# A change to a kernel

A Trainium2 kernel in raw Bass. Each change is traced through the code before it is run; then its result is given, and at the end why.

## The inputs

From the reference program:

~~~python
D_MODEL = 1024
BATCH = 1
SEQ = 256
DEPTH = 2
DEC_BATCH = 8
DEC_SEQ = 4
PAST_LEN = 2048
PAGE_SIZE = 128
N_BRANCH = 4
BRANCH_WIDTH = D_MODEL // N_BRANCH
EPS = 1e-6
GLA_HEADS = 4
GLA_HEAD_K = BRANCH_WIDTH // GLA_HEADS // 2
GLA_HEAD_V = BRANCH_WIDTH // GLA_HEADS
GLA_GATE_RANK = 16
GLA_GATE_TAU = 16.0
GLA_CHUNK = 32
MLA_HEADS = 4
MLA_NOPE_DIM = 64
MLA_ROPE_DIM = 32
MLA_V_DIM = BRANCH_WIDTH // MLA_HEADS
MLA_Q_LORA = 256
MLA_KV_LORA = 128
ROPE_THETA = 10000.0
Q_BLOCK = 128
RWKV_HEADS = 4
RWKV_HEAD = BRANCH_WIDTH // RWKV_HEADS
RWKV_DECAY_LORA = 64
RWKV_A_LORA = 64
RWKV_GATE_LORA = 128
RWKV_LN_EPS = 64e-5
MLSTM_HEADS = 4
MLSTM_HEAD_QK = BRANCH_WIDTH // MLSTM_HEADS
MLSTM_HEAD_V = BRANCH_WIDTH // MLSTM_HEADS
MLSTM_CHUNK = 64
MEM_LEN = 256
CA_HEADS = 4
CA_HEAD_DIM = D_MODEL // CA_HEADS
D_FF = 2816
CONV_W = 3
GLA_SIZES = (GLA_HEADS * GLA_HEAD_K, GLA_HEADS * GLA_HEAD_K, GLA_HEADS * GLA_HEAD_V, GLA_GATE_RANK, GLA_HEADS * GLA_HEAD_V)
~~~

The reference program's inputs, by name, type and shape:

~~~text
x_prompt: float32 [1, 256, 1024]
x_sample: float32 [8, 4, 1024]
mem_prompt: float32 [1, 256, 1024]
cache_ckv: float32 [2, 160, 128, 128]
cache_kpe: float32 [2, 160, 128, 32]
page_table: int32 [8, 16]
cache_mem_k: float32 [2, 8, 256, 4, 256]
cache_mem_v: float32 [2, 8, 256, 4, 256]
state_gla: float32 [2, 8, 4, 32, 64]
state_rwkv: float32 [2, 8, 4, 64, 64]
state_rwkv_shift: float32 [2, 8, 1024]
state_mlstm_c: float32 [2, 8, 4, 64, 64]
state_mlstm_n: float32 [2, 8, 4, 64]
state_mlstm_m: float32 [2, 8, 4]
state_conv: float32 [2, 8, 2, 2816]
norm_pre_mix: float32 [2, 1024]
norm_post_mix: float32 [2, 1024]
norm_pre_ca: float32 [2, 1024]
norm_post_ca: float32 [2, 1024]
norm_pre_ffn: float32 [2, 1024]
norm_post_ffn: float32 [2, 1024]
w_in: float32 [2, 1024, 7352]
gla_w_gate2: float32 [2, 16, 128]
gla_b_gate: float32 [2, 128]
gla_norm: float32 [2, 64]
mla_norm_q: float32 [2, 256]
mla_norm_kv: float32 [2, 128]
mla_w_uq: float32 [2, 256, 384]
mla_w_uk: float32 [2, 4, 128, 64]
mla_w_uv: float32 [2, 4, 128, 64]
rwkv_mu: float32 [2, 1024]
rwkv_w0: float32 [2, 256]
rwkv_w2: float32 [2, 64, 256]
rwkv_a0: float32 [2, 256]
rwkv_a2: float32 [2, 64, 256]
rwkv_g2: float32 [2, 128, 256]
rwkv_k_k: float32 [2, 256]
rwkv_k_a: float32 [2, 256]
rwkv_r_k: float32 [2, 4, 64]
rwkv_ln_w: float32 [2, 256]
rwkv_ln_b: float32 [2, 256]
mlstm_i_bias: float32 [2, 4]
mlstm_f_bias: float32 [2, 4]
mlstm_norm: float32 [2, 256]
w_branch: float32 [2, 4, 256, 1024]
w_out: float32 [2, 1024, 1024]
ca_norm_mem: float32 [2, 1024]
ca_w_q: float32 [2, 1024, 1024]
ca_w_k: float32 [2, 1024, 1024]
ca_w_v: float32 [2, 1024, 1024]
ca_w_o: float32 [2, 1024, 1024]
ffn_w_up: float32 [2, 1024, 5632]
ffn_conv_w: float32 [2, 3, 2816]
ffn_conv_b: float32 [2, 2816]
ffn_w_down: float32 [2, 2816, 1024]
~~~

## The kernel

This version passes the check below. Parts that the changes do not touch are left out, as marked.

~~~python
from contextlib import ExitStack
import numpy as np
import concourse.bass as bass
from concourse import mybir
F32 = mybir.dt.float32
I32 = mybir.dt.int32
ALU = mybir.AluOpType
ACT = mybir.ActivationFunctionType
AX = mybir.AxisListType
P = 128
D = 1024
KD = D // P
L = 2
TP, NB, TS = 256, 8, 4
NS = NB * TS
N = TP + NS
# ... lines 17 to 23 left out
CH = 64
NCH = TP // CH
# ... lines 26 to 75 left out
def plan():
    tiles, at = [], 0
    def add(stage, index, n, reader, hold=False):
        nonlocal at
        tiles.append((stage, index, at, n, reader))
        if not hold:
            at += n
    for j in IN_ORDER[:IN_FIRST]:
        add("in", j, KD, "dve" if j in IN_ORDER[:EARLY] else "act")
    for i in range(3):
        add("in_tok", i, 4 * KD, "act", hold=i < 2)
    for j in IN_ORDER[IN_FIRST:]:
        add("late", j, KD, "act")
    at += (-at) % SLOT
    for stage, d, n in MIXING:
        add(stage, (d, n), *((KD, "act") if stage == "gate" else (2, "dve")))
    for j in range(KD):
        add("mem_k", j, KD, "act")
    for stage in ("mem_v0", "out", "mem_v1", "ca_q", "ca_o"):
        if stage in ("mem_v0", "mem_v1"):
            add(stage, 0, 4 * KD, "act", hold=True)
            add(stage, 1, 4 * KD, "act")
        else:
            for j in range(KD):
                add(stage, j, KD, "dve" if stage == "ca_q" and j < EARLY else "act")
    for stage, j in FFN:
        add(stage, j, KD, "act" if stage == "ffn_a" and j >= 2 else "dve")
    for j in range(KD):
        add("down", j, KF, "act")
# ... lines 105 to 121 left out
BANK = [bank_of(g) for g in range(len(TILES))]
# ... lines 123 to 149 left out
    "mla_scalar": ("mla_sq", "mla_r", "mla_qlc", "mla_done"),
    "mla_vector": ("mla_cq", "mla_norm", "mla_qn", "mla_qs", "mla_own_max"),
    "mlstm_tensor": ("ml_f", "ml_turned", "ml_num", "ml_ds", "ml_mean", "ml_ss"),
    "mlstm_scalar": ("ml_log", "ml_exp", "ml_sq", "ml_r"),
    "mlstm_vector": ("ml_abs", "ml_rows", "ml_gw", "ml_k", "ml_em", "ml_dc", "ml_h", "ml_c", "ml_state", "ml_done"),
    "rwkv_tensor": ("rw_lora", "rw_kks", "rw_gated", "rw_bonus", "rw_ut", "rw_mean", "rw_ss"),
    "rwkv_scalar": ("rw_tw", "rw_sig", "rw_inv", "rw_exp", "rw_tl", "rw_utok", "rw_yc", "rw_sq", "rw_r"),
    "rwkv_vector": ("rw_pm", "rw_kk", "rw_clamped", "rw_cum", "rw_bp", "rw_bo", "rw_vec", "rw_utc", "rw_state", "rw_c", "rw_done"),
}
SERIES = {stage: series for series, stages in STAGES.items() for stage in stages}
TIMES = {series: {"norm_squares": KD, "norm_applied": KD, "norm_gained": KD, "norm_early": KD - 1}.get(series, 1)
         for series in STAGES}
PLACE = {stage: k * TIMES[series] for series, stages in STAGES.items() for k, stage in enumerate(stages)}
EACH = {series: len(stages) * TIMES[series] for series, stages in STAGES.items()}
for _n, _names in (
        (1, "halo first_scaled ca_ot"),
        (5, "gate_made"),
        (2, "ca_max ca_o ca_oc ca_p ca_pn ca_pt ca_ptc ca_s conv_halo mla_max mla_ol mla_olc mla_p mla_pn mla_pt mla_ptc mla_s"),
# ... lines 168 to 177 stand in the diff
        (22, "conv conv_state gelu"),
        (32, "load_ml stores_mem"),
        (48, "stores_rw"),
        (64, "stores"),
        (80, "stores_ml")):
    EACH.update(dict.fromkeys(_names.split(), _n))
EACH.update({"gemm_done": len(TILES), "bank_read_act": READER.count("act"), "bank_read_dve": READER.count("dve")})
EACH.update({f"slot_full{k}": 16 * len(range(k, NSLOT, RING)) for k in range(RING)})
EACH.update({f"ca_full{k}": 16 * len(range(k, 2 * NB, MEM_SLOTS)) for k in range(MEM_SLOTS)})
POOL_PAGES = (0, 0, 0, 12, 8, 8, 8, 8)
EACH.update({f"kv_full{b}": 16 * (PAGES - POOL_PAGES[b]) for b in range(NB)})
EACH.update({f"kv_full_pool{b}": 16 * POOL_PAGES[b] for b in range(NB)})
def program(nc, t_in, t_out):
    with ExitStack() as ctx:
        def sb(name, shape, dt=F32):
            return ctx.enter_context(nc.sbuf_tensor(name, shape, dt))
        sems = {}
        def S(name):
            name = SERIES.get(name, name)
            if name not in sems:
                sems[name] = ctx.enter_context(nc.semaphore(name))
            return sems[name]
        now = [0]
        def at(name, n=1):
            return S(name), n + PLACE.get(name, 0) + now[0] * EACH[SERIES.get(name, name)]
        def before(name, n=1):
# ... lines 204 to 222 left out
        ps = ctx.enter_context(nc.psum_tensor("banks", [P, 8, 512], F32))
# ... lines 224 to 257 left out
        S_BANK = (4, 5, 0, 1)
# ... lines 259 to 351 left out
        r_tok, w0 = carve(w0, 4, 256)
        r_pairs, r_x, r_off = [], [], []
        for i in range(2):
            a, w0 = carve(w0, 6, 4, CH)
            r_pairs.append(a)
            a, w0 = carve(w0, 4, CH)
            r_x.append(a)
            a, w0 = carve(w0, 4, CH)
            r_off.append(a)
        r_bv, w0 = carve(w0, 256)
        r_gt, w0 = carve(w0, 2, P)
        r_u, w0 = carve(w0, 256)
        r_st, w0 = carve(w0, 2, 64)
        r_s0, w0 = carve(w0, 2, NB * 64)
        r_uv = prf[:, 0:1024].rearrange("p (h n) -> p h n", h=2)
        r_tok2, w0 = carve(w0, 4, 256)
        r_bv2, w0 = carve(w0, 256)
        r_gt2, w0 = carve(w0, 2, P)
        assert l_end <= w0
        r_sh, w0 = carve(w0, 8, 1 + NB)
        r_pairs, r_x, r_off = r_pairs + r_pairs[:1], r_x + r_x[:1], r_off + r_off[:1]
        r_tt, r_tm, r_at, r_bt, r_rb, r_rkm = ([a[:, k, :, :] for a in r_pairs] for k in range(6))
        r_tok, r_bv, r_gt = (r_tok, r_tok2, r_tok), (r_bv, r_bv2, r_bv), (r_gt, r_gt2, r_gt)
# ... lines 375 to 382 stand in the diff
            return (4 * i + odd, kind * 2 * CH) if kind < 4 else (2 + odd, 0)
        RW_LEVELS = [(j, i) for j in range(1, 6) for i in range(2)] + [(1, 2)]
        RW_LAST = (8, 9, 10)
        mixed_rows = RE[:, :, :].rearrange("p a b -> p (a b)")[:, 0:KD * N].rearrange("p (a b) -> p a b", a=KD)
        vtf = VT[:, :, :].rearrange("p a b -> p (a b)")
        def gate_place(k):
            if k < 4:
                return (O[:, 4, :], O[:, 5, :], PR[:, MIX1, :], PR[:, SPARE, :])[k]
            return vtf[:, (k - 4) % 5 * N:((k - 4) % 5 + 1) * N]
        c_mem, w0 = carve(0, KD, MEM)
        c_mkt, w0 = carve(w0, KD, MEM)
        c_mv, w0 = carve(w0, 2, D)
        c_rs = c_mv[:, 0, 0:MEM]
        c_kv = []
        for i in range(4):
            a, w0 = carve(w0, 2 * D)
            c_kv.append(a)
        c_kv += [prf[:, i * 2 * D:(i + 1) * 2 * D] for i in range(2)]
# ... lines 401 to 429 left out
        def chunks(ap):
            return ap[:, 0:TP].rearrange("p (c t) -> p c t", t=CH)
# ... lines 432 to 460 left out
        with nc.Block() as block:
            @block.sync
            def _(sp):
# ... lines 464 to 466 left out
                for layer in range(L):
# ... lines 468 to 487 left out
                    second, third = page_numbers(sp, 2, (0, 1, 2)), page_numbers(sp, 3, (3,))
                    sp.wait_ge(*at("gemm_done", slot_done(N_IN - 4)))
                    cache(sp, layer, 2, second)
# ... lines 491 to 511 left out
            def _(pool):
                dma(pool, "load_shift", r_hs[:, :, :], dram(0, "shift"))
                added = 0
                for layer in range(L):
                    now[0] = layer
                    def fold(norm):
                        nonlocal added
                        pool.wait_ge(*at(norm + "_sq", 1))
                        for k in range(1, KD):
                            pool.wait_ge(*at(norm + "_sq", k + 1))
                            ins = nc.gpsimd.tensor_tensor(SQ[:, 0, :], SQ[:, 0, :], SQ[:, k, :], ALU.add)
# ... lines 523 to 572 left out
                    dma(pool, "stores_rw", dram(layer, "rwkv_p", t_out), r_st[:, :, :])
# ... lines 574 to 600 left out
            def _(pe):
                for layer in range(L):
                    now[0] = layer
                    mm = nc.tensor.matmul
                    def add(out, lhs, rhs):
                        return mm(out, lhs, rhs, start=False, stop=True, skip_group_check=True)
                    def put(out, lhs, rhs):
                        return mm(out, lhs, rhs, start=True, stop=True, skip_group_check=True)
# ... lines 609 to 612 left out
                    def fence(ins):
                        fences[0] += 1
                        ins.then_inc(S("rows_free"), 1)
                        pe.wait_ge(*at("rows_free", fences[0]))
# ... lines 617 to 623 left out
                    def fill(blocks):
                        for i in range(filled[0], filled[0] + blocks):
# ... lines 626 to 629 left out
                            last = mm(ps[:, BANK[g], 0:N], block_of(t[2] + k), H[:, k, :], start=k == 0, stop=k == KD - 1)
# ... lines 631 to 633 left out
                    def gemm(g, rhs, lhs=None, width=N, normed=None):
                        stage, _, first, n, _ = TILES[g]
                        bank_free(g)
                        bank = BANK[g]
                        if lhs is None:
                            for k in range(n):
# ... lines 640 to 642 left out
                                last = mm(ps[:, bank, 0:width], block_of(first + k), rhs(k), start=k == 0, stop=k == n - 1)
                        else:
                            for k in range(n // 4):
# ... lines 646 to 649 left out
                                last = mm(ps[0:a.shape[1], bank, :], a, four, start=k == 0, stop=k == n // 4 - 1)
# ... lines 651 to 658 left out
                    def mix(until):
                        for g, t, k in mixture[mixed[0]:until]:
                            d, n = t[1]
                            if k == 0:
                                bank_free(g)
                                if t[0] == "up" and d == 0 and n >= 2:
                                    pe.wait_ge(*at("ml_done" if n == 3 else "rw_done"))
                            slot_here(t[2] + k)
                            last = mm(ps[:, BANK[g], 0:N], block_of(t[2] + k), H[:, k, :] if t[0] == "gate" else O[:, 2 * n + k, :],
                                      start=k == 0, stop=k == t[3] - 1)
                            if k == t[3] - 1:
                                last.then_inc(S("gemm_done"), 1)
                        mixed[0] = until
                    def sum_squares(name, ks=range(KD), sq=SQ, bank=7):
                        for k in ks:
                            pe.wait_ge(*at(name + "_sq", k + 1))
                            last = mm(ps[:, bank, 0:sq.shape[2]], C("ones"), sq[:, k, :], start=k == 0, stop=k == KD - 1)
                            if k == KD - 1:
                                last.then_inc(S(name + "_ss"), 1)
                    def projection(stage, rhs, norm):
# ... lines 679 to 681 left out
                        mm(ps[:, 7, 0:N], C("ones"), SQ[:, 0, :], start=True, stop=False)
                        pe.wait_ge(*at(norm + "_sq", KD))
                        mm(ps[:, 7, 0:N], C("ones"), SQ[:, KD - 1, :], start=False, stop=True).then_inc(S(norm + "_ss"), 1)
                    def early(tiles, norm):
                        for g, t in tiles:
                            bank_free(g)
                        def part(g, t, k):
                            slot_here(t[2] + k)
                            return mm(ps[:, BANK[g], 0:N], block_of(t[2] + k), H[:, k, :], start=k == 0, stop=k == KD - 1)
# ... lines 691 to 718 left out
                    for k in range(KD):
                        slot_here(t[2] + 4 * k)
                        for j in range(4):
                            last = mm(ps[NS * j:NS * j + NS, BANK[g], 0:P], H[:, k, TP:N], block_of(t[2] + 4 * k + j),
# ... lines 723 to 729 left out
                    for i, (c0, n) in enumerate(TT):
                        for h in range(4):
                            r = slice(32 * h, 32 * h + 32)
# ... lines 733 to 736 left out
                    for odd in range(2):
                        b0 = 64 * odd
                        for h in range(4):
                            r = slice(32 * h, 32 * h + 32)
# ... lines 741 to 743 left out
                        if not odd:
                            fence(last)
                    for h in range(4):
                        r = slice(32 * h, 32 * h + 32)
# ... lines 748 to 752 left out
                    o_heads = [(h, slice(32 * h, 32 * h + 32), ps[64 * (h % 2):64 * (h % 2) + 64, h // 2, :]) for h in range(4)]
                    for i, (c0, n) in enumerate(TT):
                        for h, r, out in o_heads:
                            last = mm(out[:, c0:c0 + n], VT[0:n, i, h * 64:(h + 1) * 64], g_att[0:n, i, h * n:(h + 1) * n],
                                      start=i == 0, stop=True, skip_group_check=True)
                    fence(last)
                    for c in range(1, NCH):
                        for h, r, out in o_heads:
                            last = add(out[:, c * CH:(c + 1) * CH], g_st[r, c, :], g_q[r, c * CH:(c + 1) * CH])
                    for b in range(NB):
                        j = TP + b * TS
                        for h, r, out in o_heads:
                            last = add(out[:, j:j + TS], g_s0[r, b, :], g_q[r, j:j + TS])
                    last.then_inc(S("gla_o"), 1)
                    pe.wait_ge(*at("mla_sq"))
                    mm(ps[:, 4, 0:N], C("ones"), m_sq[:, 0, :], start=True, stop=False)
                    mm(ps[:, 4, 0:N], C("ones"), m_sq[:, 1, :], start=False, stop=True)
# ... lines 770 to 776 left out
                    for j in range(4):
                        for k in range(2):
                            last = mm(ps[:, 2 + j, 0:N], M("uq", k * 512 + j * P, k * 512 + (j + 1) * P), m_cqn[:, k, :],
# ... lines 780 to 793 left out
                    for qt in range(2):
                        nk = (qt + 1) * P
                        q = slice(qt * P, (qt + 1) * P)
                        for odd in range(2):
                            if odd:
                                fence(last)
                            two = [(h, slice(32 * h, 32 * h + 32), ps[:, 2 * qt + h // 2, 256 * odd:256 * odd + nk])
                                   for h in (odd, 2 + odd)]
                            for h, r, out in two:
                                put(out, m_ql[:, h, q], m_ck[:, 0:nk])
                            for h, r, out in two:
                                last = add(out, m_qp[r, q], m_kp[r, 0:nk])
                        last.then_inc(S("mla_s"), 1)
                    fill(16)
                    for qt in range(2):
# ... lines 809 to 815 left out
                        for h in range(4):
                            for b in range(qt + 1):
                                last = mm(ps[:, qt, h * P:(h + 1) * P], m_cktok[:, b, :], m_pt[:, b, h, :],
# ... lines 819 to 823 left out
                    for b in range(NB):
                        g, f = b // 2, b % 2
                        add(ps[0:NS, 2, NS * g:NS * g + NS], m_qz[:, g, 32 * f:32 * f + 32], m_ck[:, TP:N])
                    for b in range(NB):
                        g, f = b // 2, b % 2
                        last = add(ps[0:NS, 2, NS * g:NS * g + NS], m_qpz[0:32, g, P * f:P * f + 32], m_kp[0:32, TP:N])
                    last.then_inc(S("mla_own"), 1)
                    def scores(b):
                        g, f = b // 2, b % 2
                        bank = S_BANK[g]
# ... lines 834 to 838 left out
                        out = [ps[32 * j:32 * j + 32, bank, :].rearrange("p (i k) -> p i k", i=4) for j in range(4)]
                        for j in range(4):
                            mm(out[j], m_qz[:, g, 32 * f:32 * f + 32], turned(b, j), start=f == 0, stop=True, skip_group_check=True)
                        for k in range(0, P, 32):
                            for j in range(4):
                                last = add(out[j][:, :, k:k + 32], m_qpz[:, g, P * f + k:P * f + k + 32], rotary(b, j))
# ... lines 845 to 860 left out
                    def values(g):
                        pe.wait_ge(*at("mla_pts", g + 1))
                        put(ps[:, 2, 384:385], C("sum_own", P), m_sums[:, 0:1])
                        add(ps[:, 2, 384:385], C("sum_own", P), m_sums[:, 1:2])
                        for b in (2 * g, 2 * g + 1):
                            c = P + P * (b % 2)
                            for i in range(4):
                                for j in range(4):
                                    r = slice(32 * j, 32 * j + 32)
                                    mm(ps[r, 2, c:c + P], m_pts[:, i, r], latents(b, j)[:, i, :],
                                       start=i == 0 and b % 2 == 0, stop=True, skip_group_check=True)
                            last = add(ps[0:NS, 2, c:c + P], m_pot[:, 0:NS], m_cktok[0:NS, 2, :])
# ... lines 873 to 902 left out
                    mix(3)
                    maxima(2)
                    mix(5)
                    maxima_back(2)
                    mix(6)
# ... lines 908 to 910 left out
                    mix(8)
# ... lines 912 to 914 left out
                    mix(9)
                    outputs(2)
                    mix(12)
                    shares(3)
                    mix(14)
                    values(3)
                    mix(15)
# ... lines 922 to 927 left out
                    mix(16)
# ... lines 929 to 944 left out
                    mix(20)
                    pe.wait_ge(*at("ml_k"))
                    for hp in range(2):
                        if hp:
                            pe.wait_ge(*at("ml_em"))
                        for h in (2 * hp, 2 * hp + 1):
# ... lines 951 to 953 left out
                            add(bias[:, 256:416], ident, C("bias_m", 416)[:, 256:416])
                            add(bias[:, 0:256], sel, l_nm[0:4, 0:TP])
                            add(bias[:, 256:416], sel, l_nm[0:4, P:N]).then_inc(S("ml_b"), 1)
                        if hp:
                            mix(24)
# ... lines 959 to 967 left out
                        mix(22 + 4 * hp)
                    pe.wait_ge(*at("ml_w", 4))
                    halves = [(h, slice(64 * (h % 2), 64 * (h % 2) + 64), h // 2) for h in range(4)]
                    def lhs(den, h, i, n):
                        return C("ones", 64, n) if den else VT[0:n, i, 256 + h * 64:256 + (h + 1) * 64]
                    sums = [(den, h, r, hp, ps[r, 3 * hp if den else 4 + hp, :]) for den in range(2) for h, r, hp in halves]
# ... lines 974 to 977 left out
                    for den, h, r, hp, out in sums:
                        add(out[:, P:TP], lhs(den, h, 1, P), l_w[:, h, 256:384])
                    for den, h, r, hp, out in sums:
                        put(out[:, TP:N], lhs(den, h, 2, NS), l_w[0:NS, h, 384:416])
                    for b in range(NB):
                        for den, h, r, hp, out in sums[:4]:
                            add(out[:, TP + b * TS:TP + (b + 1) * TS], l_c0[r, hp, b * 64:(b + 1) * 64],
                                l_qw[r, hp, b * TS:(b + 1) * TS])
                    for den, h, r, hp, out in sums[4:]:
                        last = add(out[:, TP:N], C("ones", 64, 64, r.start), l_nq[r, hp, :])
                    last.then_inc(S("ml_num"), 1)
                    pe.wait_ge(*at("ml_em"))
                    for h, r, hp in halves:
                        s = slice(64 * hp, 64 * hp + NS)
                        put(ps[r, 1 + hp, :], l_kw[s, 2, h * 64:(h + 1) * 64], l_vb[s, h % 2, :])
                    mix(28)
                    pe.wait_ge(*at("ml_dc"))
                    for i in range(2):
                        for h, r, hp in halves:
                            hc = slice(h * 64, (h + 1) * 64)
                            mm(ps[r, 3, hp * 64:(hp + 1) * 64], l_kw[:, i, hc], VT[:, i, 256 + h * 64:256 + (h + 1) * 64],
                               start=i == 0 and hp == 0, stop=True, skip_group_check=True)
                    for i in range(2):
                        for h, r, hp in halves:
                            add(ps[r, 3, P + hp:P + hp + 1], l_kw[:, i, h * 64:(h + 1) * 64], C("ones", 1))
                    for h, r, hp in halves:
                        last = add(ps[r, 3, 136 + hp * NB:136 + (hp + 1) * NB], l_kw[0:NS, 2, h * 64:(h + 1) * 64],
                                   C("batch", NB, NS))
                    last.then_inc(S("ml_ds"), 1)
                    mix(36)
# ... lines 1008 to 1011 left out
                    mix(46)
# ... lines 1013 to 1016 left out
                    mix(56)
                    pe.wait_ge(*at("rw_tw"))
                    pe.wait_ge(*at("ml_state"))
                    for hp in range(2):
                        c = slice(hp * P, (hp + 1) * P)
# ... lines 1022 to 1029 left out
                    mix(66)
# ... lines 1031 to 1034 left out
                    mix(74)
# ... lines 1036 to 1039 left out
                    mix(82)
                    pe.wait_ge(*at("rw_vec"))
                    def rw_pairs(i):
                        c0, n = TT[i]
                        t = slice(c0, c0 + n)
                        if i == 2:
                            pe.wait_ge(*at("rw_st", 4))
                            pe.wait_ge(*at("rw_uc", 4))
                        m = min(n, CH)
                        if i == 1:
                            pe.wait_ge(*at("rw_tokc", 2))
                        for kind, (a, b) in enumerate(((r_al, r_be), (r_be, r_al), (r_rkd, r_al), (r_be, r_rd), (r_rkd, r_rd))):
                            if kind == 4 and i == 1:
                                pe.wait_ge(*at("rw_pairm", 1))
                            for hp in range(2):
                                for p0 in range(0, n, m):
                                    tc = slice(c0 + p0, c0 + p0 + m)
                                    for h, r, _ in halves[2 * hp:2 * hp + 2]:
                                        j, c = rw_place(i, kind, h % 2)
# ... lines 1059 to 1066 stand in the diff
                                    last = turn(ps[0:n, RW_TOKENS[i][two], c:c + P], src[:, hp, t])
                            last.then_inc(S("rw_tok"), 1)
                    def chunks_of(i):
                        return [slice(0, NS)] if i == 2 else [slice(0, CH), slice(CH, P)]
                    def crossed(s):
                        return slice(CH - s.start, P - s.start)
                    def rw_x(level):
                        for j, i in RW_LEVELS[level:level + 2]:
                            pe.wait_ge(*at("rw_off", level + 1 + i))
                        if level:
                            pe.wait_ge(*at("rw_tm", level))
                        for h in range(4):
                            for s in chunks_of(0):
                                for i, out in ((0, s), (1, crossed(s))):
                                    last = put(ps[out, RW_BANKS[i][0], h * CH:(h + 1) * CH], r_off[i][s, h, :], r_tm[i][s, h, :])
                                    if h == 3 and s.start:
                                        last.then_inc(S("rw_x"), 1)
                    def rw_y(level):
                        j, i = RW_LEVELS[level]
                        pe.wait_ge(*at("rw_xc", level + 1))
                        if level > 1:
                            pe.wait_ge(*at("rw_t", level - 1))
                        for h in range(4):
                            c = slice(h * CH, (h + 1) * CH)
                            for s in chunks_of(i):
                                put(ps[s, RW_BANKS[i][1], c], r_x[i][s, h, :], r_tt[i][s, h, :])
                                last = put(ps[crossed(s), i, c], r_tt[i][s, h, :], r_x[i][s, h, :])
                        last.then_inc(S("rw_y"), 1)
                    def rw_y_last(level):
                        pe.wait_ge(*at("rw_xc", level + 2))
                        pe.wait_ge(*at("rw_t", level))
                        for h in range(4):
                            for s in chunks_of(0):
                                for i, out in ((0, s), (1, crossed(s))):
                                    last = put(ps[out, RW_BANKS[i][1], h * CH:(h + 1) * CH], r_x[i][s, h, :], r_tt[i][s, h, :])
                                    if h == 3 and s.start:
# ... lines 1103 to 1108 stand in the diff
                    def rw_y_samples():
                        pe.wait_ge(*at("rw_xc", 11))
                        for h in range(4):
                            last = put(ps[0:NS, RW_BANKS[2][1], h * NS:(h + 1) * NS], r_x[2][0:NS, h, 0:NS], r_tt[2][0:NS, h, 0:NS])
# ... lines 1113 to 1165 stand in the diff
                            hc = slice(h * 64, (h + 1) * 64)
                            put(ps[r, 1, hp * 64:(hp + 1) * 64], tok[s, 1, hc], r_u[s, hc])
                            last = add(ps[r, 1, hp * 64:(hp + 1) * 64], tok[s, 2, hc], tok[s, 3, hc])
                        for h, r, hp in halves:
                            hc = slice(h * 64, (h + 1) * 64)
                            put(ps[r, 4 + hp, cc], r_u[s, hc], r_rb[i][s, h, :])
                            last = add(ps[r, 4 + hp, cc], tok[s, 3, hc], r_rkm[i][s, h, :])
                        if c:
                            fence(last)
# ... lines 1175 to 1188 stand in the diff
                    pe.wait_ge(*at("rw_bgc", 3))
                    pe.wait_ge(*at("load_rw", 16))
                    for h, r, hp in halves:
                        hc = slice(h * 64, (h + 1) * 64)
                        add(ps[r, 4 + hp, N:N + NS], r_bv[2][0:NS, hc], r_tt[2][0:NS, h, 0:NS])
                    for b in range(NB):
                        if b == 4:
                            mix(160)
                        for h, r, hp in halves:
                            both = ps[r, 4 + hp, TP:N + NS].rearrange("p (k b t) -> p k b t", k=2, b=NB)[:, :, b, :]
                            last = add(both, r_s0[r, hp, b * 64:(b + 1) * 64], r_rg[r, hp, b, :, :])
                    last.then_inc(S("rw_u"), 1)
                    mix(164)
                    pe.wait_ge(*at("rw_uc", 5))
                    for hp in range(2):
                        last = turn(ps[0:NS, 1, hp * P:(hp + 1) * P], r_x[2][:, hp, 0:NS])
                    last.then_inc(S("rw_ut"), 1)
                    mix(168)
                    pe.wait_ge(*at("rw_utc"))
                    for h, r, hp in halves:
                        add(ps[r, 4 + hp, TP:N], r_u[0:NS, h * 64:(h + 1) * 64], r_rb[2][0:NS, h, 0:NS])
                    for h, r, hp in halves:
                        add(ps[r, 4 + hp, TP:N], r_tok[2][0:NS, 3, h * 64:(h + 1) * 64], r_rkm[2][0:NS, h, 0:NS])
                    mix(170)
                    pe.wait_ge(*at("rw_tl"))
                    for h, r, hp in halves:
                        s = slice(64 * hp, 64 * hp + 64)
                        last = put(ps[r, 2 + hp, :], r_tok[2][s, 1, h % 2 * 64:h % 2 * 64 + 64], r_uv[s, h % 2, :])
                    last.then_inc(S("rw_ds"), 1)
                    mix(172)
# ... lines 1219 to 1222 left out
                    mix(176)
# ... lines 1224 to 1227 left out
                    mix(next(i for i, (g, t, k) in enumerate(mixture) if t[:2] == ("up", MIX[MEM_SUMS_AT + 1])))
                    sum_squares("mem", sq=c_mkt, bank=4)
                    mix(len(mixture))
# ... lines 1231 to 1246 left out
                    def mem_scores(g):
                        for b in (2 * g, 2 * g + 1):
                            mem_here(b)
                            k_t = c_kv[b % MEM_SLOTS].rearrange("p (a s) -> p a s", a=KD)
                            for h in range(4):
                                for j in range(2):
                                    last = mm(ps[32 * h:32 * h + 32, 4 + g, b % 2 * MEM:(b % 2 + 1) * MEM], O[:, 2 * h + j, TP:N],
# ... lines 1254 to 1264 left out
                    for qt in range(2):
                        q = slice(qt * P, (qt + 1) * P)
                        for h in range(4):
                            for j in range(2):
                                last = mm(ps[:, 2 * qt + h // 2, h % 2 * MEM:(h % 2 + 1) * MEM], O[:, 2 * h + j, q],
# ... lines 1270 to 1282 left out
                    for qt in range(2):
                        pe.wait_ge(*at("ca_ptc", qt + 1))
                        for h in range(4):
                            for j in range(2):
                                d = 2 * h + j
                                for b in range(2):
                                    last = mm(ps[:, 4 * (1 - qt) + d // 4, d % 4 * P:(d % 4 + 1) * P], c_mv[:, b, d * P:(d + 1) * P],
# ... lines 1290 to 1293 left out
                    for b in range(NB):
# ... lines 1295 to 1298 left out
                        for s in range(2):
                            for h in range(4):
                                r = slice(32 * h, 32 * h + 32)
                                last = mm(ps[r, 2, 0:256], c_pts[:, b, s, r], v_b[:, s, 256 * h:256 * h + 256],
# ... lines 1303 to 1317 left out
            def _(act):
# ... lines 1319 to 1322 left out
                for layer in range(L):
# ... lines 1324 to 1326 left out
                    def copy(out, in_, signal=None):
                        step(A(out, in_, ACT.Copy), signal)
                    def wait(name, n=1):
                        act.wait_ge(*at(name, n))
                    def tile_ready(g):
                        wait("gemm_done", g + 1)
                    def rms(name, rs=RS, bank=7):
                        wait(name + "_ss")
                        step(A(rs, ps[:, bank, 0:rs.shape[1]], ACT.Ln, bias=eps, scale=1.0 / D))
# ... lines 1336 to 1460 left out
                    def gate_out(later=False):
                        k, (g, t) = next(gates)
                        if k >= 4:
                            wait("ml_ds")
                        if k >= 9:
                            wait("bank_read_dve", READ_NO[tiles_of("up")[k - 5][0]])
                        tile_ready(g)
                        step(A(gate_place(k), ps[:, BANK[g], 0:N], ACT.Copy if later else ACT.Sigmoid), "bank_read_act")
                        return gate_place(k)
                    raw_gates = [gate_out(later=True), gate_out(later=True)]
# ... lines 1471 to 1482 left out
                    gate_out()
                    gate_out()
                    tables(LOG_EXP)
                    raw_gates = [gate_out(later=True)]
# ... lines 1487 to 1497 left out
                    gate_out()
# ... lines 1499 to 1502 left out
                    raw_gates = [gate_out(later=True)]
# ... lines 1504 to 1510 left out
                    raw_gates.append(gate_out(later=True))
                    tables(SIGMOID)
                    gates_made(*raw_gates)
                    gate_out()
                    def rw_tokens(i):
                        n = TT[i][1]
                        for k, j in enumerate(RW_TOKENS[i]):
                            wait("rw_tok", 2 * i + k + 1)
                            copy(r_tok[i][0:n, 2 * k:2 * k + 2, :], ps[0:n, j, :].rearrange("p (a b) -> p a b", a=2), "rw_tokc")
                    def rw_level(level):
                        j, i = RW_LEVELS[level]
                        n, m = TT[i][1], min(TT[i][1], CH)
                        wait("rw_x", level + 1)
                        src = ps[:, RW_BANKS[i][0], 0:4 * m].rearrange("p (h s) -> p h s", h=4)
                        if i == 1:
                            copy(r_x[1][0:CH, :, :], src[CH:P])
                            copy(r_x[1][CH:P, :, :], src[0:CH], "rw_xc")
                        else:
                            copy(r_x[i][0:n, :, 0:m], src[0:n], "rw_xc")
                    def rw_bv_gt(i):
# ... lines 1531 to 1557 stand in the diff
                    gate_out()
                    for j in range(1, 4):
# ... lines 1560 to 1572 stand in the diff
                    wait("rw_c")
                    step(A(r_t, r_a, ACT.Square), "rw_sq")
                    tables(LOG_EXP)
                    wait("rw_ss")
                    step(A(r_s, ps[:, 4:6, 0:N], ACT.Ln, bias=eps_r, scale=1.0 / 64))
                    step(A(r_s, r_s, ACT.Exp, scale=-0.5), "rw_r")
                    tables(SIGMOID)
                    for k in range(18, len(MIX)):
                        gate_out()
                        if 0 <= k - MEM_SQUARES_AT < KD // 2:
                            if k == MEM_SQUARES_AT:
                                wait("load_mem", 16)
                            squares("mem", c_mem, c_mem, c_mkt, ks=range(2 * (k - MEM_SQUARES_AT), 2 * (k - MEM_SQUARES_AT) + 2))
                        if k == MEM_SCALED_AT:
                            tables(LOG_EXP)
                            rms("mem", c_rs, 4)
                            tables(SIGMOID)
                    tables(LOG_EXP)
# ... lines 1591 to 1656 left out
            def _(dve):
                step = Steps(dve, "dve_step")
                for layer in range(L):
                    now[0] = layer
                    v = nc.vector
                    def wait(name, n=1):
                        dve.wait_ge(*at(name, n))
# ... lines 1664 to 1672 left out
                    def copy(out, in_, signal=None):
                        step(v.tensor_copy(out, in_), signal)
                    def fill(out, value, signal=None):
                        step(v.memset(out, value), signal)
                    MUL, ADD, SUB, MAX, MIN = ALU.mult, ALU.add, ALU.subtract, ALU.max, ALU.min
# ... lines 1678 to 1717 left out
                    tt(chunks(g_t2), bc(chunks(g_cum)[:, :, CH - 1:CH], [P, NCH, CH]), chunks(g_cum), SUB)
# ... lines 1719 to 1739 left out
                    for c in range(1, NCH):
                        e = (c + 1) * CH - 1
# ... lines 1742 to 1958 left out
                    for hp in range(2):
                        a, b = r_cse[:, hp, :], r_cs[:, hp, :]
                        tt(chunks(a), bc(chunks(b)[:, :, CH - 1:CH], [P, NCH, CH]), chunks(b), SUB)
# ... lines 1962 to 1979 left out
                    def sizes(i):
                        return TT[i][1], min(TT[i][1], CH)
                    def mask(i, name, heads, j=0):
                        n, m = sizes(i)
                        o = CON[name] + j * CH
# ... lines 1985 to 1991 left out
                    def rw_masks(i):
# ... lines 1993 to 2003 left out
                        tt(tile_of(r_tt, i), tile_of(r_at, i), mask(i, "level_c", 4), MUL)
# ... lines 2005 to 2012 left out
                    def rw_turned_adds(level):
                        j, i = RW_LEVELS[level]
                        wait("rw_y", level + 1)
                        for to, of in ((0, CH), (CH, 0)):
                            half = r_tm[i][to:to + CH, :, :]
                            tt(half, half, by_head(ps[of:of + CH, i, 0:4 * CH], CH), ADD, "rw_tm" if to else None)
                    def rw_adds(level):
# ... lines 2020 to 2023 left out
                        if level == 9:
                            for to, of in ((0, CH), (CH, 0)):
                                half = r_tt[i][to:to + CH, :, :]
                                tt(half, half, by_head(src[of:of + CH], m), ADD, "rw_t" if to else None)
                        else:
                            tt(tile_of(r_tt, i), tile_of(r_tt, i), by_head(src[0:n], m), ADD, "rw_t")
# ... lines 2030 to 2046 left out
                    for c in range(NCH):
                        e = (c + 1) * CH - 1
                        wait("rw_ds", c + 1)
                        for hp in range(2):
                            src = ps[:, 1, hp * 64:(hp + 1) * 64]
                            sig = "rw_st" if hp else None
                            if c:
                                stt(r_st[:, hp, :], r_st[:, hp, :], r_dec[:, hp, e:e + 1], src, MUL, ADD, sig)
                            else:
                                copy(r_st[:, hp, :], src, sig)
# ... lines 2057 to 2062 left out
                    wait("rw_tokc", 6)
                    for hp in range(2):
                        spread(r_uv, 64 * hp + NS, r_tok[2][0:NS, 3, hp * P:(hp + 1) * P])
                    up_out()
                    wait("rw_utok")
                    for hp in range(2):
                        spread(r_uv, 64 * hp, r_u[0:NS, hp * P:(hp + 1) * P], "rw_utc" if hp else None)
                    up_out()
                    wait("rw_ds", 5)
# ... lines 2072 to 2091 left out
                    def mem_maxima(g):
                        b2 = slice(2 * g, 2 * g + 2)
# ... lines 2094 to 2096 left out
                    def mem_shares(g):
                        b2 = slice(2 * g, 2 * g + 2)
# ... lines 2099 to 2103 left out
                    def mem_turned(g):
                        b2 = slice(2 * g, 2 * g + 2)
# ... lines 2106 to 2111 left out
                    for qt in range(2):
                        wait("ca_s", qt + 1)
                        q = slice(4 * qt, 4 * qt + 4)
                        step(v.tensor_reduce(c_mx[:, q], ps[:, 2 * qt:2 * qt + 2, :].rearrange("p a (b s) -> p (a b) s", b=2), AX.X, MAX))
                        ts(c_nm[:, q], c_mx[:, q], -SCALE_CA, None, MUL, signal="ca_max")
                    for qt in range(2):
                        wait("ca_p", qt + 1)
                        q = slice(4 * qt, 4 * qt + 4)
# ... lines 2120 to 2174 left out
def constants():
    c = np.zeros((P, NCON), np.float32)
    def put(name, a):
        c[:a.shape[0], CON[name]:CON[name] + a.shape[1]] = a
# ... lines 2179 to 2183 left out
    same, r4, c4 = row // CH == col // CH, row[:NS], col[:, :NS]
# ... lines 2185 to 2187 left out
    tok, key = row % CH, np.arange(CH)[None, :]
# ... lines 2189 to 2208 left out
        at = CON["sel_p"] + h // 2 * P + h % 2 * 64
# ... lines 2210 to 2217 left out
    first = np.r_[np.arange(TP) % CH == 0, np.arange(NS) % TS == 0]
# ... lines 2219 to 2257 left out
def kernel(**inputs):
# ... lines 2259 to 2310 left out
    two = lambda t: np.ascontiguousarray(t.reshape(L, NB, 2, P, 64).transpose(0, 3, 2, 1, 4).reshape(L, P, 2, NB * 64))
    a["rwkv"] = two(i["state_rwkv"].transpose(0, 1, 2, 4, 3))
    a["shift"] = np.ascontiguousarray(i["state_rwkv_shift"].reshape(L, NB, 8, P).transpose(0, 3, 2, 1))
    a["ml_c"] = two(i["state_mlstm_c"])
# ... lines 2315 to 2328 left out
    two = lambda t: t.reshape(L, 2, 64, 2, -1, 64).transpose(0, 4, 3, 1, 2, 5).reshape(L, -1, 4, 64, 64)
# ... lines 2330 to 2332 left out
    mm = tok(o["ml_m_ps"])
    return (y[:TP].reshape(1, TP, D), y[TP:].reshape(NB, TS, D),
# ... lines 2335 to 2339 left out
            two(o["rwkv_p"]).transpose(0, 1, 2, 4, 3), two(o["rwkv_s"]).transpose(0, 1, 2, 4, 3),
            shift[:, :1], shift[:, 1:],
            two(o["ml_c_p"]), two(o["ml_c_s"]),
            rows(o["ml_n_p"].reshape(L, P, 2, 1)), rows(o["ml_n_s"]),
            mm[:, :1], mm[:, 1:], conv[:, :1], conv[:, 1:])
~~~

## The check

Each version is built for the chip and then run in the instruction-level simulator with its race detector on. The run must end, and the outputs must be finite and agree with the reference within bounds. A version can fail by a data race, a semaphore race, a deadlock, NaN or inf, wrong values, a read of memory that it has not written, or a refusal by the build. The simulator fills memory that was never written with NaN and refuses most reads of bytes that still belong to an earlier tile.

## Change 1, to the kernel above

~~~diff
--- before.py
+++ after.py
@@ -168,10 +168,12 @@
         (3, "rw_bg rw_bgc rw_pair rw_pairm"),
         (4, "ca_max_s ca_p_s ca_pn_s ca_pt_s ca_pts ml_b ml_e ml_s ml_w mla_max_s mla_maxt mla_nm mla_ols mla_os mla_ot mla_p_s mla_pt_s "
             "mla_pts mla_top mla_topt rw_st"),
-        (5, "rw_ds rw_u rw_uc"),
+        (4, "rw_u"),
+        (16, "rw_u0"),
+        (5, "rw_ds rw_uc"),
         (6, "rw_tok rw_tokc"),
         (8, "ca_o_s ca_ss_s mixed mla_pv page_scores"),
-        (12, "rows_free"),
+        (10, "rows_free"),
         (8, "rw_tm"),
         (11, "rw_off rw_t rw_x rw_xc rw_y"),
         (16, "load_conv load_gla load_m0 load_mat load_mem load_rw load_shift stores_conv"),
@@ -375,8 +377,8 @@
         r_rkd, r_rd, r_dec = r_csx, r_cse, r_rh
         r_rg = r_gt[2].rearrange("p a b -> p (a b)")[:, 0:2 * NB * 2 * TS].rearrange("p (h b k t) -> p h b k t", h=2, b=NB, k=2)
         RW_BANKS = ((4, 5), (2, 3), (1, 2))
-        RW_BG = ((4, 5), (2, 3), (0, 1))
-        RW_TOKENS = ((4, 5), (0, 1), (0, 0))
+        RW_BG = ((4, (5, 0)), (2, (3, 1)), (0, (1,)))
+        RW_TOKENS = ((4, 5), (0, 1), (0, 1))
         def rw_place(i, kind, odd):
             if i == 2:
                 return 2 + odd, kind * 2 * NS
@@ -1059,8 +1061,6 @@
                                         last = put(ps[p0:p0 + m, j, c + hp * m:c + (hp + 1) * m], a[r, hp, tc], b[r, hp, tc])
                         last.then_inc(S("rw_pair"), 1)
                         for two, sources in enumerate(((r_al, r_kk), (r_cs, SQ[:, 4:6, :]))):
-                            if i == 2 and two:
-                                pe.wait_ge(*at("rw_tokc", 5))
                             for kind, src in enumerate(sources):
                                 for hp in range(2):
                                     c = kind * 256 + hp * P
@@ -1103,6 +1103,7 @@
                                         last.then_inc(S("rw_y"), 1)
                     def rw_x_samples():
                         pe.wait_ge(*at("rw_off", 11))
+                        pe.wait_ge(*at("rw_tokc", 6))
                         for h in range(4):
                             last = put(ps[0:NS, RW_BANKS[2][0], h * NS:(h + 1) * NS], r_off[2][0:NS, h, 0:NS], r_tm[2][0:NS, h, 0:NS])
                         last.then_inc(S("rw_x"), 1)
@@ -1113,53 +1114,55 @@
                         last.then_inc(S("rw_y"), 1)
                     def rw_bg(i):
                         n, m, (bv, gt) = TT[i][1], min(TT[i][1], CH), RW_BG[i]
-                        for s in chunks_of(i):
-                            if s.start:
-                                fence(last)
-                            for h, r, hp in halves:
+                        for h, r, hp in halves:
+                            for bank, s in zip(gt, chunks_of(i)):
                                 c = hp * n + s.start
-                                last = put(ps[r, gt, c:c + m], r_tok[i][s, 0, h * 64:(h + 1) * 64], r_tt[i][s, h, 0:m])
+                                put(ps[r, bank, c:c + m], r_tok[i][s, 0, h * 64:(h + 1) * 64], r_tt[i][s, h, 0:m])
                         for h in range(4):
                             hc = slice(h * 64, (h + 1) * 64)
                             for s in chunks_of(i):
                                 last = put(ps[s, bv, hc], r_bt[i][s, h, 0:m], r_tok[i][s, 3, hc])
                         last.then_inc(S("rw_bg"), 1)
                     rw_pairs(0)
-                    mix(92)
+                    mix(88)
                     rw_pairs(1)
-                    mix(102)
+                    mix(98)
                     pe.wait_ge(*at("rw_tokc", 4))
                     for level in range(0, 10, 2):
                         rw_x(level)
-                        mix(104 + 2 * level)
+                        mix(100 + 5 * level // 2)
                         if level in RW_LAST:
                             rw_y_last(level)
                         else:
                             rw_y(level)
                             rw_y(level + 1)
-                        mix(106 + 2 * level)
+                        mix(min(103 + 5 * level // 2, 122))
                     pe.wait_ge(*at("rw_t", 10))
                     rw_bg(0)
                     rw_bg(1)
-                    mix(124)
+                    mix(126)
+                    for i in range(2):
+                        pe.wait_ge(*at("rw_bgc", i + 1))
+                        for h in range(4):
+                            for s in chunks_of(i):
+                                mm(ps[s, 0, i * 256 + h * 64:i * 256 + (h + 1) * 64], r_tt[i][s, h, :], r_bv[i][s, h * 64:(h + 1) * 64],
+                                   start=i == 0 and h == 0, stop=True, skip_group_check=True).then_inc(S("rw_u0"), 1)
                     for c in range(NCH):
                         i = c // 2
                         s = slice(64 * (c % 2), 64 * (c % 2) + 64)
                         cc = slice(c * CH, (c + 1) * CH)
-                        pe.wait_ge(*at("rw_bgc", i + 1))
                         if c:
                             pe.wait_ge(*at("rw_st", c))
-                        for h, r, hp in halves:
-                            hc = slice(h * 64, (h + 1) * 64)
-                            last = mm(ps[s, 0, hc], r_tt[i][s, h, :], r_bv[i][s, hc], start=h == 0, stop=c == 0,
-                                      skip_group_check=True)
                         for odd in ((c % 2, 1 - c % 2) if c else ()):
                             if odd != c % 2:
                                 fence(last)
+                            else:
+                                pe.wait_ge(*at("rw_u0", 16))
                             for h, r, hp in halves[odd::2]:
-                                last = add(ps[s, 0, h * 64:(h + 1) * 64], r_gt[i][r, hp, s], r_st[r, hp, :])
-                        last.then_inc(S("rw_u"), 1)
-                        mix(126 + 4 * c)
+                                last = add(ps[s, 0, i * 256 + h * 64:i * 256 + (h + 1) * 64], r_gt[i][r, hp, s], r_st[r, hp, :])
+                        if c:
+                            last.then_inc(S("rw_u"), 1)
+                        mix(128 + 4 * c)
                         pe.wait_ge(*at("rw_uc", c + 1))
                         tok = r_tok[i]
                         for h, r, hp in halves:
@@ -1175,14 +1178,13 @@
                             for h, r, hp in halves:
                                 last = add(ps[r, 4 + hp, cc], r_st[r, hp, :], r_rd[r, hp, cc])
                         last.then_inc(S("rw_ds"), 1)
-                        mix(128 + 4 * c)
+                        mix(130 + 4 * c)
                     rw_pairs(2)
                     mix(148)
                     rw_x_samples()
                     mix(150)
                     rw_y_samples()
                     mix(152)
-                    pe.wait_ge(*at("rw_tokc", 6))
                     pe.wait_ge(*at("rw_t", 11))
                     rw_bg(2)
                     mix(158)
@@ -1531,27 +1533,32 @@
                         n, (bv, gt) = TT[i][1], RW_BG[i]
                         wait("rw_bg", i + 1)
                         copy(r_bv[i][0:n, :], ps[0:n, bv, 0:256])
+                        gt, second = gt[0], gt[-1]
                         if i == 2:
                             for hp in range(2):
                                 copy(r_rg[:, hp, :, 0, :], smp(r_rd[:, hp, :]))
                                 copy(r_rg[:, hp, :, 1, :], per_batch(ps[:, gt, hp * NS:(hp + 1) * NS], TS), "rw_bgc" if hp else None)
                         else:
-                            copy(r_gt[i][:, :, 0:n], ps[:, gt, 0:2 * n].rearrange("p (a b) -> p a b", a=2), "rw_bgc")
+                            for s, bank in zip((slice(0, CH), slice(CH, P)), (gt, second)):
+                                copy(r_gt[i][:, :, s], ps[:, bank, 0:2 * n].rearrange("p (a b) -> p a b", a=2)[:, :, s],
+                                     "rw_bgc" if s.start else None)
                     rw_tokens(0)
-                    gate_out()
                     rw_tokens(1)
                     gate_out()
                     for level in range(10):
                         rw_level(level)
-                        if level == 5:
+                        if level in (1, 5):
                             gate_out()
                     gate_out()
                     rw_bv_gt(0)
                     rw_bv_gt(1)
                     for c in range(NCH):
                         s = slice(64 * (c % 2), 64 * (c % 2) + 64)
-                        wait("rw_u", c + 1)
-                        copy(r_u[s, :], ps[s, 0, 0:256], "rw_uc")
+                        if c:
+                            wait("rw_u", c)
+                        else:
+                            wait("rw_u0", 16)
+                        copy(r_u[s, :], ps[s, 0, c // 2 * 256:c // 2 * 256 + 256], "rw_uc")
                         if c == 2:
                             gate_out()
                     rw_tokens(2)
@@ -1560,13 +1567,13 @@
                         copy(r_tok[2][NS * j:NS * j + NS, 1, 0:P], r_tok[2][0:NS, 1 + j % 2, j // 2 * P:(j // 2 + 1) * P],
                              "rw_tl" if j == 3 else None)
                     rw_level(10)
+                    gate_out()
                     rw_bv_gt(2)
+                    wait("rw_u", 4)
+                    copy(r_x[2][:, 0:2, 0:NS], ps[:, 4:6, N:N + NS], "rw_uc")
                     gate_out()
-                    wait("rw_u", 5)
-                    copy(r_x[2][:, 0:2, 0:NS], ps[:, 4:6, N:N + NS], "rw_uc")
                     wait("rw_ut")
                     copy(r_u[0:NS, :], ps[0:NS, 1, 0:256], "rw_utok")
-                    gate_out()
                     wait("rw_ds", 5)
                     copy(r_a, ps[:, 4:6, 0:N], "rw_yc")
                     gate_out()
~~~

### Trace

1. The hunks, in order.
 - EACH: `rw_u` 5→4, new `rw_u0` 16, `rows_free` 12→10.
 - Banks: `RW_BG` gets two gate banks per prefill tile, (5,0) and (3,1). `RW_TOKENS[2]` becomes (0,1).
 - `rw_pairs`: the wait on `rw_tokc` 5 goes. `rw_x_samples` gains a wait on `rw_tokc` 6.
 - `rw_bg`: the fence goes and the chunks go to separate banks. Mix limits move.
 - The `r_tt`×`r_bv` products leave the chunk loop for 16 early matmuls in bank 0, columns `i*256`.
 - PE tail: mix 130+4c; the late `rw_tokc` 6 wait goes.
 - ACT: two gate copies, new `rw_u`/`rw_u0` waits, moved `gate_out` calls.

2. Semaphore totals. Fences before RWKV: one for `if not odd`, one after the first `o_heads` loop, two in the `mla_s` loop, making 4. The chunk loop fences once for `odd != c % 2` and once for `if c`, for c=1..3, making 6. The total is 10. The old 12 had two more, from `rw_bg(0)` and `rw_bg(1)`. `rw_u`: c=1,2,3 and the sample total give 4; ACT waits for 1,2,3 and then 4. `rw_u0`: 2 tiles × 4 heads × 2 chunks = 16. In layer 1 the waits ask for 32, reached only by all increments. `rw_uc`: four chunk copies and one sample copy, 5. Counts agree.

3. Can the unfenced gate products collide? With `zip(gt, chunks_of(i))`, tile 0 sends s=0:64 (row tile 0) to bank 5 and s=64:128 (row tile 64) to bank 0; tile 1 uses banks 3 and 1. The Trainium skill's PSUM page forbids different row tiles writing one bank × quadrant at once. Each gate bank here sees one row tile. The bv products in bank 4 or 2 have row tile s and output partitions s, so their quadrants differ. For i=2 there is one chunk and one bank, `(1,)`. No collision.

4. Are banks 0 and 1 free when `rw_bg` writes them? Their last users are the turned products of `rw_y`, levels 0 to 7, read by `rw_turned_adds`, which signals `rw_tm`. `rw_x(8)` waits for `rw_tm` 8. Banks 4 and 2 are covered by `rw_xc` 10 in `rw_y_last`; banks 5 and 3 by `rw_t` 10. Closed.

5. Do the two gate copies pick up the right columns? The PE writes `c = hp*n + s.start`, width 64: columns 0:64 and 128:192 in bank 5, 64:128 and 192:256 in bank 0. ACT reads 0:256 as (2,128) and then `[:, :, s]`, the same ranges. `rw_bgc` is raised once, on the second copy, behind the first in ACT's FIFO.

6. Early products. `rw_bgc` 1 orders them after ACT's read of bank 0; `rw_bgc` 2 orders tile 1's. The flag `i == 0 and h == 0` is true for both chunks, so the bits of the whole 2 KiB bank are cleared on partitions 0:64 and on 64:128. Every later matmul finds clear bits in its own columns and overwrites; i=1 lands in 256:512, also clear. The row tile equals the output half, so quadrants stay apart. At c=2, `add` to columns 256:512 on partitions 0:64 finds bits set by i=1 and accumulates. No flag there clears the bank again before c=3.

7. Chunk loop. c=0: ACT waits for all 16 and copies partitions 0:64, columns 0:256. The PE waits for `rw_uc` 1 before using `r_u`. c=1: `rw_st` 1 is awaited, then heads of parity 1 (row tile 64) add on partitions 64:128, then a fence, then row tile 0. The first group shares its row tile with the early products, and `rw_u0` 16 has passed anyway. c=3: ACT waits for `rw_u` 3 and reads 64:128, columns 256:512. Bank 1, now a gate bank, is written at c=0 after `rw_bgc` 2, so ACT's read of it is over.

8. Sample tokens. `rw_pairs(2)` waits for `rw_st` 4 and `rw_uc` 4. The first covers DVE's reads of bank 1, the second ACT's reads of bank 0. The two token groups use banks 0 and 1, so the removed `rw_tokc` 5 wait has nothing left to protect. `rw_x_samples` writes bank 1 after `rw_tokc` 6; that wait also covers `rw_bg(2)`, which reads `r_tok[2]` and writes bank 0. Its bank 1 write follows `rw_xc` 11. The later transposes in bank 1 follow `rw_uc` 5, behind `rw_bgc` 3 in ACT's order.

9. Aliases. `r_tt[2]`, `r_bv[2]` and `r_gt[2]` are tile 0's buffers. The early products read tile 0 before c=0, and the first overwrite needs `rw_pair` or `rw_bg` of tile 2. Moving the reads earlier only widens that gap.

10. Can the moved gates and mix limits deadlock? MIXING and `bank_free` are left out. A gate takes 8 blocks, an up 2. `range(18, len(MIX))` says 18 gates come before, and counting `gate_out` back from there makes the first one of this section gate 9. Suppose gate k starts at 10k−8 and needs gate k−1 read. Then gate 14 starts at 132, and c=1's `mix(134)` would wait for the gate read after c=2: a cycle.

11. That supposition is wrong. In the passing code the gate-16 read stood after `wait("rw_ut")`, while the PE ran `mix(164)` before raising `rw_ut`; a start of gate 17 at 162 would have hung there. A start at 10k−6 fits both. Gate 14 then starts at 134, gate 17 at 164.

12. New limits on that layout. Gate 9 ends at 92 and is read after tokens 1; `mix(98)`, which starts gate 10 at 94, follows `rw_pairs(1)`. Gate 10 ends at 102, inside `mix(103)`; it is read after level 1, and gate 11 starts at 104, in `mix(105)`. Gate 11 ends at 112, inside `mix(113)`; it is read after level 5, and gate 12 starts at 114, in `mix(115)`. Gate 12 ends at 122, the cap, and is read after level 9; gate 13 starts in `mix(126)`. c=1's `mix(134)` stops just short of gate 14. c=2's `mix(136)` comes after `rw_u` 2 is raised, so ACT can copy and read gate 13. Gate 15 ends at 152, which is reached before `rw_bg(2)` in PE order. Gate 16 ends at 162, inside `mix(164)`, before ACT waits for `rw_ut`. No cycle.

13. The ups are read by DVE at places left out. Under this layout the up at 102 to 104 finishes in `mix(105)` instead of `mix(104)`, one `rw_y` pair later, and the one at 112 to 114 in `mix(115)`. Whether an `up_out` stands ahead of a level that needs it cannot be settled from the printed lines; this is the remaining risk.

14. Weighing. Counts, banks, bits and row tiles all close. The riskiest new access is the early write into bank 0, just used for gate products; `pe.wait_ge(*at("rw_bgc", i + 1))` closes it. The possible fault left is a deadlock through the unseen order of DVE's up reads. The forecast is a pass.

Verdict before the run: it passes the check (chance of passing: 82 in 100).

### Result

The version passed the check. It also gave the right result on a Trainium2 chip.

## Why change 1 passed

A near version deadlocked:

~~~text
DeadlockException: Deadlock detected!
simulate(): machine quiescent with 41 timeline(s) still parked — deadlock:
  Core 0: PE waits for an instruction of its own.
  Core 0: PE is stuck at I-8051 (Matmult, kernel.py:610): rows_free (Sem172) is 11 and must b
~~~

From that version to this one:

~~~diff
--- before.py
+++ after.py
@@ -174,5 +174,5 @@
         (6, "rw_tok rw_tokc"),
         (8, "ca_o_s ca_ss_s mixed mla_pv page_scores"),
-        (12, "rows_free"),
+        (10, "rows_free"),
         (8, "rw_tm"),
         (11, "rw_off rw_t rw_x rw_xc rw_y"),
@@ -1146,6 +1146,6 @@
                         for h in range(4):
                             for s in chunks_of(i):
-                                put(ps[s, 0, i * 256 + h * 64:i * 256 + (h + 1) * 64], r_tt[i][s, h, :],
-                                    r_bv[i][s, h * 64:(h + 1) * 64]).then_inc(S("rw_u0"), 1)
+                                mm(ps[s, 0, i * 256 + h * 64:i * 256 + (h + 1) * 64], r_tt[i][s, h, :], r_bv[i][s, h * 64:(h + 1) * 64],
+                                   start=i == 0 and h == 0, stop=True, skip_group_check=True).then_inc(S("rw_u0"), 1)
                     for c in range(NCH):
                         i = c // 2
~~~

The rule comes from the code: `at` adds `now[0] * EACH[...]`, so a semaphore's `EACH` must equal its increments per layer. The change removes the two fences of `rw_bg(0)` and `rw_bg(1)`. Left are four before RWKV and six in the chunk loop, and `(10, "rows_free"),` says so.

The near version kept 12. Its message fits: PE is stuck with `rows_free` at 11, ten from layer 0 and one from layer 1's first fence. That fence asks for 1 + 12 = 13 (the message is cut before the number), and only PE raises the semaphore, hence "PE waits for an instruction of its own".

The near version also used `put` for all early products. By the Trainium skill's PSUM page, each `start=True` clears the written bits of the whole bank on its quadrants. The last one would have left earlier heads' bits clear, and the chunk loop's `add` would have overwritten `r_tt`×`r_bv`. Wrong values would be likely; the deadlock came first, so no completed run shows it. Here `start=i == 0 and h == 0` clears once per partition half, before any product to be kept there.

The split gate banks hold because each receives one row tile, so the removed fences guard nothing.

The trace in hindsight. The forecast was right. Step 2 decided the point on which the near version failed: 4 + 6 = 10 fences, confirmed by the value 11 in layer 1. Step 6 closed the bank-clearing risk, and steps 3 and 4 the removed fences and bank reuse. The start 10k−8 of step 10 was a supposition, which step 11 replaced. Steps 10 to 12 rested on a gate layout inferred while MIXING and `bank_free` are left out; the pass agrees with it but does not prove it. Step 13's doubt about the unseen `up_out` order is settled: no deadlock arose, and the chip's result was right.

To carry over. When a change removes fences from a loop body, recount the semaphore's increments per layer and compare with its per-layer constant, since the mismatch shows only in the second layer. To be exact about order: when products are gathered in one bank before the matmuls that add to them, check that the start flag clears each quadrant only before the first of them.
